# A change to a kernel

A Trainium2 kernel in raw Bass. Each change is traced through the code before it is run; then its result is given, and at the end why.

## The inputs

From the reference program:

~~~python
D_MODEL = 1024
BATCH = 1
SEQ = 512
DEPTH = 2
N_EVEN = (DEPTH + 1) // 2
N_ODD = DEPTH // 2
NORM_EPS = 1e-6
SSD_HEAD_DIM = 64
SSD_HEADS = 16
SSD_GROUPS = 2
SSD_HEADS_PER_GROUP = SSD_HEADS // SSD_GROUPS
SSD_STATE = 128
SSD_CHUNK = 128
CONV_WIDTH = 4
D_SSM = SSD_HEADS * SSD_HEAD_DIM
CONV_DIM = D_SSM + 2 * SSD_GROUPS * SSD_STATE
GLA_HEADS = 4
GLA_KEY_DIM = D_MODEL // 2
GLA_VAL_DIM = D_MODEL
GLA_HEAD_K = GLA_KEY_DIM // GLA_HEADS
GLA_HEAD_V = GLA_VAL_DIM // GLA_HEADS
GLA_GATE_RANK = 16
GLA_GATE_NORM = 16.0
GLA_CHUNK = 64
IN_SIZES = (D_SSM, CONV_DIM, SSD_HEADS, GLA_KEY_DIM, GLA_KEY_DIM, GLA_VAL_DIM, GLA_VAL_DIM, GLA_GATE_RANK)
IN_COLS = sum(IN_SIZES)
MIX_WIDTH = D_SSM + GLA_VAL_DIM
MLA_HEADS = 16
MLA_NOPE = 64
MLA_ROPE = 32
MLA_V = 64
MLA_Q_RANK = 384
MLA_KV_RANK = 256
ROPE_THETA = 10000.0
ATTN_BLOCK = 128
FFN_HIDDEN = -(-(8 * D_MODEL) // (3 * 256)) * 256
DEPTH_2 = 1
HG_HEADS = 8
HG_DK = 128
HG_DV = 128
HG_CHUNK = 64
RET_HEADS = 4
def setup_inputs(seed=0):
    out = dict(first_inputs(seed))
    for name, value in second_inputs(seed + 1).items():
        if name != "x":
            out[name + "_2"] = value
    return out
def setup_inputs(seed=0):
    import zlib
    import numpy as np
    out = dict(_drawn_inputs(seed))
    spreads = {}
    factors = {'ssd_norm': 2.933,
     'gla_norm': 3.985,
     'mix_norm_odd': 5.926,
     'q_lora_norm': 8.0,
     'kv_lora_norm': 6.973,
     'q_nope_norm': 8.0,
     'q_rope_norm': 8.0,
     'k_nope_norm': 8.0,
     'k_rope_norm': 8.0,
     'norm_mix_w_2': 3.226,
     'hg_norm_w_2': 24.043,
     'norm_ffn_w_2': 27.424,
     'final_norm_w_2': 7.752}
    for name, (base, spread) in spreads.items():
        noise = np.random.default_rng([zlib.crc32(name.encode()), seed]).standard_normal(out[name].shape)
        drawn = base * np.exp(spread * noise) if base else spread * noise
        out[name] = jnp.asarray(drawn.astype(out[name].dtype))
    for name, factor in factors.items():
        out[name] = (out[name] * factor).astype(out[name].dtype)
    return out
~~~

## The kernel

This version passes the check below. Parts that the changes do not touch are left out, as marked.

~~~python
import math
from contextlib import ExitStack, nullcontext
import numpy as np
import concourse.bass as bass
from concourse import mybir
F32 = mybir.dt.float32
F32R = mybir.dt.float32r
I32 = mybir.dt.int32
U32 = mybir.dt.uint32
ALU = mybir.AluOpType
ACT = mybir.ActivationFunctionType
AX = mybir.AxisListType
# ... lines 13 to 26 left out
        self.sem = ctx.enter_context(nc.semaphore(name))
        self.base = 0
    def at(self, n):
        return self.base + n
# ... lines 31 to 54 left out
    for name, top, low in (("q_sum_even", 1.5, 3.0), ("q_sum_odd", 3.0, 1.5)):
# ... lines 56 to 132 left out
        self.lo_done = tally("lo_done")
# ... lines 134 to 180 left out
        at, n = CONST_AT[name]
# ... lines 182 to 184 left out
    at = CONST_AT["ident"][0]
# ... lines 186 to 266 left out
    def low(self, dve, k):
        c = self.c
        dve.wait_ge(c.input_high.sem, c.input_high.at(k + 1))
        dve.scalar_tensor_tensor(c.h_lo[:, k, :], c.xT[:, k, :], self.weight(k), c.h_hi[:, k, :].bitcast(F32),
                                 ALU.mult, ALU.subtract).then_inc(c.input_low.sem, 1)
# ... lines 272 to 319 left out
    at = slice(SLOT, SLOT + width)
# ... lines 321 to 324 left out
    at = slice(SLOT, SLOT + width)
    pool.wait_ge(c.hi_done.sem, c.hi_done.at(2))
    pool.tensor_tensor(c.w_lo[:, at], c.ring[:, at], c.w_hi[:, at].bitcast(F32), ALU.subtract).then_inc(c.lo_done.sem, 1)
class Normal:
# ... lines 329 to 334 left out
        self.made, self.high, self.low, self.odd_low = c.normal_made, c.normal_high, c.normal_low, c.normal_odd_low
# ... lines 336 to 368 left out
        def low(k):
            dve.wait_ge(self.high.sem, self.high.at(k + 1))
            dve.tensor_tensor(self.lo(k), self.whole[:, k % 4, :], self.hi(k).bitcast(F32), ALU.subtract
                              ).then_inc(self.low.sem, 1)
# ... lines 373 to 385 left out
    def ready(self, pe, k):
        if k in self.BY_POOL:
            pe.wait_ge(self.odd_low.sem, self.odd_low.at(self.BY_POOL.index(k) + 1))
        else:
            pe.wait_ge(self.low.sem, self.low.at((0, 1, 2, 4, 6).index(k) + 1))
# ... lines 391 to 418 left out
        at = slice(s * SLOT, s * SLOT + piece.shape[1])
# ... lines 420 to 427 left out
        at = slice(k * P, (k + 1) * P)
# ... lines 429 to 851 left out
    def low(self, pool, m):
        c = self.c
        pool.wait_ge(c.hi_done.sem, c.hi_done.at(1 + m))
        pool.tensor_tensor(self.slot(c.w_lo, m), self.slot(c.ring, m), self.slot(c.w_hi, m).bitcast(F32), ALU.subtract
                           ).then_inc(c.lo_done.sem, 1)
# ... lines 857 to 906 left out
class FirstTiles:
# ... lines 908 to 924 left out
    def low(self, engine, k):
        engine.wait_ge(self.cut.sem, self.cut.at(k + 1))
        engine.tensor_tensor(self.lo(k), self.src(k), self.hi(k).bitcast(F32), ALU.subtract
                             ).then_inc((self.pool_lows if k in self.by_pool else self.lows).sem, 1)
    def products(self, pe, k, tiles=(0, 1)):
        c = self.c
        if k in self.by_pool:
            pe.wait_ge(self.pool_lows.sem, self.pool_lows.at(self.by_pool.index(k) + 1))
        else:
            pe.wait_ge(self.lows.sem, self.lows.at(self.by_vector.index(k) + 1))
        at = slice(k * P, (k + 1) * P)
# ... lines 936 to 1361 left out
def forget_attention(c, q, k, F, v, out, roots, gate, masks, masks_loaded, fill, first, block):
# ... lines 1363 to 1365 left out
    with ExitStack() as ctx:
# ... lines 1367 to 1401 left out
        with nullcontext(block):
# ... lines 1403 to 1563 left out
                        fill.silu_evicted(act, 3 + a)
                head_log(H - 4, 2)
                head_root(H - 4, 2)
                first.high(act, 0)
                keep_turn(H - 2)
                keep_turn(H - 1)
                outputs(H - 2)
                first.high(act, 1)
                outputs(H - 1)
                first.high(act, 2)
                first.high(act, 3)
                first.high(act, 4)
                sum_log(H - 2)
                sum_log(H - 1)
                head_root(H - 2, 2)
                for h in range(5, H):
                    first.high(act, h)
            @block.vector
            def _(dve):
                dve.sem_inc(c.bank_free.sem, 2)
                def decay(h, l):
                    if l == 0:
                        dve.wait_ge(diag_done.sem, diag_done.at(h + 1))
                        dve.tensor_tensor(q(h), q(h), F(h), ALU.mult).then_inc(q_made.sem, 1)
                        return
                    w = 2 ** (l - 1)
                    if l == 1:
                        dve.wait_ge(q_made.sem, q_made.at(h + 1))
                    else:
                        dve.wait_ge(moved.sem, moved.at(move(h, l - 1)))
                        dve.wait_ge(grown.sem, grown.at(growth(h, l - 1)))
                    if l <= MASKED:
                        dve.wait_ge(level_done.sem, level_done.at(level(h, l - 1)))
                    else:
                        dve.wait_ge(region_done.sem, region_done.at(region(h, l - 1)))
                    n = T // (2 * w)
                    by = products(h, w).rearrange("p (n x) -> p n x", x=2)
                    halves = lambda t: t.rearrange("p (n x w) -> p n x w", x=2, w=w)
                    for t, x in ((k(h), 0), (q(h), 1)):
                        dve.tensor_tensor(halves(t)[:, :, x, :], halves(t)[:, :, x, :],
                                          by[:, :, 1 - x].unsqueeze(2).broadcast_to([P, n, w]), ALU.mult).then_inc(moved.sem, 1)
                    dve.tensor_tensor(products(h, 2 * w), by[:, :, 0], by[:, :, 1], ALU.mult).then_inc(grown.sem, 1)
                def keep(h, l):
                    n = level(h, l) - 1
                    dve.wait_ge(level_done.sem, level_done.at(n + 1))
                    if n < 4:
                        dve.wait_ge(zeroed.sem, zeroed.at(1))
                        dve.wait_ge(masks_loaded.sem, masks_loaded.at(16))
                    if l == 0 and h >= 4:
                        dve.wait_ge(summed.sem, summed.at(h - 3))
                    masked(h, l, n % 2).then_inc(kept.sem, 1)
                def keep_base(h):
                    dve.wait_ge(region_done.sem, region_done.at(region(h, LV - 1)))
                    masked(h, MASKED, BASE[h % 2]).then_inc(base_kept.sem, 1)
                def masked(h, l, bank):
                    return dve.copy_predicated(A[:, h % 4, :].rearrange("p (n t) -> p n t", t=P),
                                               cut(masks, l).unsqueeze(1).broadcast_to([P, NCH, P]),
                                               c.ps[:, bank, :].rearrange("p (n t) -> p n t", t=P))
                def states(h):
                    if h >= 2:
                        dve.wait_ge(summed.sem, summed.at(h - 1))
                    dve.wait_ge(s_summed.sem, s_summed.at(h + 1))
                    for j in range(CARRY):
                        n = CARRY * h + j
                        bank = cut(c.ps[:, STATE[h], :], j)
                        if j:
                            dve.wait_ge(s_made.sem, s_made.at(n))
                            dve.scalar_tensor_tensor(S[:, h % 2, j, :], S[:, h % 2, j - 1, :], dec[:, h, j:j + 1], bank,
                                                     ALU.mult, ALU.add).then_inc(s_made.sem, 1)
                        else:
                            dve.tensor_copy(S[:, h % 2, 0, :], bank).then_inc(s_made.sem, 1)
                def last_gate(h):
                    dve.wait_ge(fill.curved.sem, fill.curved.at(h + 1))
                    dve.wait_ge(o_squared.sem, o_squared.at(h + 1))
                    dve.tensor_tensor(out(h), c.ps[:, OUT[h], :], gate(h), ALU.mult).then_inc(last_gated.sem, 1)
                def normal(h):
                    if h < H - 2:
                        dve.wait_ge(gated.sem, gated.at(h + 1))
                    else:
                        dve.wait_ge(last_gated.sem, last_gated.at(h - H + 3))
# ... lines 1644 to 1649 stand in the diff
                    for l in range(1, LV + 1):
                        for h in (a, a + 1):
                            if l <= MASKED:
                                keep(h, l - 1)
                            decay(h, l)
                            if l == LV:
                                keep_base(h)
                            if (h, l) == (H - 2, LV - 1):
                                normal(0)
                        if a and l in (2, 3):
# ... lines 1660 to 1665 stand in the diff
                normal(1)
                normal(2)
                first.low(dve, 1)
                last_gate(H - 2)
                normal(3)
                first.low(dve, 2)
                last_gate(H - 1)
                normal(4)
                first.low(dve, 3)
                normal(5)
                first.low(dve, 4)
                first.low(dve, 5)
                normal(6)
                normal(7)
                first.low(dve, 6)
                first.low(dve, 7)
            @block.gpsimd
            def _(pool):
                def gated_head(h):
                    pool.wait_ge(o_free.sem, o_free.at(h + 1))
                    pool.wait_ge(fill.curved.sem, fill.curved.at(h + 1))
                    pool.tensor_tensor(out(h), out(h), gate(h), ALU.mult).then_inc(gated.sem, 1)
                pool.sem_inc(c.lo_done.sem, 2)
# ... lines 1689 to 1700 stand in the diff
                gated_head(5)
                pool.wait_ge(base_kept.sem, base_kept.at(H))
                fill.low_both(pool)
    c.spend(1, zeroed)
    c.spend(H, diag_done, q_made, base_kept, turned, turn_kept, summed, o_squared, o_summed, o_log, o_rstd)
    c.spend(H - 2, sum_kept, o_free, gated)
    c.spend(2, last_gated)
    c.spend(H * MASKED, level_done, kept)
    c.spend(2 * H, region_done)
    c.spend(2 * H * LV, moved)
    c.spend(H * LV, grown)
    c.spend(H, s_summed)
    c.spend(CARRY * H, s_made)
    fill.close(direct=True, both=True)
class Decayed:
    def __init__(self, c, ctx, early, q, k, B):
        self.c, self.q, self.k, self.B = c, q, k, B
        self.across = c.sb(ctx, "k_across", [P, 4, T // 2])
        self.moved = c.sb(ctx, "moved", [P, 8, T])
        self.A = c.sb(ctx, "scores", [P, 2, T])
        self.later = c.sb(ctx, "later", [P, P], I32)
        self.dec = c.sb(ctx, "chunk_decay", [P, 4, NCH])
        self.E = c.sb(early, "decays", [P, 2, 2, T])
        self.gain = c.sb(early, "gains", [P, 3, 4, 8])
        tally = c.tally
        self.spread, self.grown, self.shrunk, self.gains_left, self.gains = (
            tally("spread"), tally("grown"), tally("shrunk"), tally("gains_left"), tally("gains"))
        self.decayed, self.carried, self.zeroed = tally("decayed"), tally("carried"), tally("zeroed")
    def kend(self, h):
        return self.moved[:, 2 * h, :]
    def qbegin(self, h):
        return self.moved[:, 2 * h + 1, :]
    def middles(self):
        return self.B[:].rearrange("p h (n w) -> p h n w", w=64)[:, :, :, 31]
    def vector(self, dve):
        B4 = self.B[:].rearrange("p h (j w) -> p h j w", w=P)
        mid = self.middles()
        def spread(h):
            if h >= 2:
                dve.wait_ge(self.decayed.sem, self.decayed.at(2 * (h - 1)))
            b = self.B[:, h, :].rearrange("p (n w) -> p n w", w=64)
            dve.tensor_tensor(self.E[:, h % 2, 0, :].rearrange("p (n w) -> p n w", w=64), b,
                              b[:, :, 31:32].broadcast_to([P, 8, 64]), ALU.subtract).then_inc(self.spread.sem, 1)
        def decay(h):
            q, k = self.q(h), self.k(h)
            dve.wait_ge(self.grown.sem, self.grown.at(h + 1))
            dve.scalar_tensor_tensor(q, q, 128.0 ** -0.5, self.E[:, h % 2, 1, :], ALU.mult, ALU.mult).then_inc(self.decayed.sem, 1)
            dve.wait_ge(self.shrunk.sem, self.shrunk.at(h + 1))
            dve.tensor_tensor(k, k, self.E[:, h % 2, 0, :], ALU.mult).then_inc(self.decayed.sem, 1)
        spread(0)
        spread(1)
        dve.tensor_tensor(self.gain[:, 0, :, :].rearrange("p h (j x) -> p h j x", x=2),
                          B4[:, :, :, P - 1].unsqueeze(3).broadcast_to([P, 4, NCH, 2]),
                          mid.rearrange("p h (j x) -> p h j x", x=2), ALU.subtract).then_inc(self.gains_left.sem, 1)
        dve.tensor_tensor(self.gain[:, 1, :, 0:4], mid[:, :, 1:8:2], mid[:, :, 0:8:2], ALU.subtract).then_inc(self.gains_left.sem, 1)
        dve.memset(self.A[:], 0.0).then_inc(self.zeroed.sem, 1)
        dve.tensor_copy(self.later[:], self.c.tri).then_inc(self.zeroed.sem, 1)
        for h in range(4):
            decay(h)
            if h + 2 < 4:
                spread(h + 2)
    def carry(self, dve):
        for h in range(4):
            def by(to, of, gain):
                n = gain.shape[1]
                dve.tensor_tensor(to.rearrange("p (n w) -> p n w", w=64), of, gain.unsqueeze(2).broadcast_to([P, n, 64]),
                                  ALU.mult).then_inc(self.carried.sem, 1)
            dve.wait_ge(self.decayed.sem, self.decayed.at(2 * h + 2))
            dve.wait_ge(self.gains.sem, self.gains.at(3))
            halves = self.k(h).rearrange("p (n w) -> p n w", w=64)
            by(self.kend(h), halves, self.gain[:, 0, h, :])
            by(self.across[:, h, :], halves[:, 0:8:2, :], self.gain[:, 1, h, 0:4])
            by(self.qbegin(h), self.q(h).rearrange("p (n w) -> p n w", w=64), self.gain[:, 2, h, :])
        dve.wait_ge(self.carried.sem, self.carried.at(12))
    def steps(self):
        def exps(h):
            def step(act):
                act.wait_ge(self.spread.sem, self.spread.at(h + 1))
                if h >= 2:
                    act.wait_ge(self.decayed.sem, self.decayed.at(2 * (h - 1)))
# ... lines 1781 to 2065 left out
    fill.close(direct=True, both=True)
# ... lines 2067 to 2071 left out
        self.low = c.sb(ctx, "gk_low", [P, 4, T])
# ... lines 2073 to 2103 left out
        c, low = self.c, self.low
# ... lines 2105 to 2268 left out
                    def low(p, m):
                            u, at = m % 2, slice((2 * (m % 2) + m // 2) * D, (2 * (m % 2) + m // 2 + 1) * D)
                            pool.wait_ge(c.hi_done.sem, c.hi_done.at(1 + m) + p * 4)
                            pool.tensor_tensor(c.w_lo[:, at], c.ring[:, u * SLOT:u * SLOT + D], c.w_hi[:, at].bitcast(F32),
                                               ALU.subtract).then_inc(c.lo_done.sem, 1)
# ... lines 2274 to 2422 left out
                def low(p):
                    at = slice(p % 2 * SLOT, p % 2 * SLOT + pieces[p].shape[1])
                    pool.wait_ge(c.hi_done.sem, c.hi_done.at(p + 1))
                    pool.tensor_tensor(c.w_lo[:, at], c.ring[:, at], c.w_hi[:, at].bitcast(F32), ALU.subtract
                                       ).then_inc(c.lo_done.sem, 1)
# ... lines 2428 to 3093 left out
    def low(self, dve, t):
        dve.wait_ge(self.high_made.sem, self.high_made.at(t + 1))
        dve.tensor_tensor(self.lo(t), self.whole[:, t % 4, :], self.hi(t).bitcast(F32), ALU.subtract
                          ).then_inc(self.low_made.sem, 1)
# ... lines 3098 to 3133 left out
    def low(self, dve, k):
        dve.wait_ge(self.high_made.sem, self.high_made.at(k + 1))
        dve.tensor_tensor(self.lo(k), self.a(k), self.hi(k).bitcast(F32), ALU.subtract).then_inc(self.low_made.sem, 1)
# ... lines 3137 to 3231 left out
LOW = -3e38
# ... lines 3233 to 3245 left out
def top16(dve, values, alt, out_v, out_i):
    return [lambda n: dve.max(out_v(n)[:, 0:8], values(n)),
            lambda n: dve.max_index(out_i(n)[:, 0:8], out_v(n)[:, 0:8], values(n)),
            lambda n: dve.match_replace(alt(n), out_v(n)[:, 0:8], values(n), LOW),
# ... lines 3250 to 3274 left out
def peer_stream(c, hh, hl, out):
    nc, d = c.nc, c.dram
    w = d["w_peer_q"]
    with ExitStack() as ctx:
# ... lines 3279 to 3356 left out
        with nc.Block() as block:
# ... lines 3358 to 3574 left out
                def low(m, i):
                    pool.wait_ge(c.hi_done.sem, c.hi_done.at(1) + m)
                    pool.tensor_tensor(at_slot(c.w_lo, i), at_slot(c.ring, i), at_slot(c.w_hi, i).bitcast(F32), ALU.subtract
                                       ).then_inc(c.lo_done.sem, 1)
# ... lines 3579 to 3733 left out
            def _(dve):
# ... lines 3735 to 3748 left out
                def choose(t):
                    ch.link(dve.tensor_copy(tf[:, t].rearrange("p m k -> p (m k)"), ti[:, t].rearrange("p m k -> p (m k)")))
                    def index(s):
                        return (tf[:, t].rearrange("p (h s) m -> p h s m", s=2)[:, :, s, :].unsqueeze(2)
                                .broadcast_to([P, 8, K16, K16]))
                    def pick(s):
                        return hot[:, s, :, :].rearrange("p (h k) m -> p h k m", k=K16)
                    Lanes(ch, 2).run([
# ... lines 3757 to 3762 left out
                        lambda s: dve.tensor_tensor(pick(s), pick(s), index(s), ALU.mult),
# ... lines 3764 to 3828 left out
                def low(n, i):
                    dve.wait_ge(weight_hi_done.sem, weight_hi_done.at(1) + n)
                    dve.tensor_tensor(weight_lo[:, i, :], act_in[:, i, :], weight_hi[:, i, :].bitcast(F32), ALU.subtract
                                      ).then_inc(weight_lo_done.sem, 1)
# ... lines 3833 to 4002 left out
~~~

## The check

Each version is built for the chip and then run in the instruction-level simulator with its race detector on. The run must end, and the outputs must be finite and agree with the reference within bounds. A version can fail by a data race, a semaphore race, a deadlock, NaN or inf, wrong values, a read of memory that it has not written, or a refusal by the build. The simulator fills memory that was never written with NaN and refuses most reads of bytes that still belong to an earlier tile.

## Change 1, to the kernel above

~~~diff
--- before.py
+++ after.py
@@ -1644,6 +1644,7 @@
                     dve.wait_ge(o_rstd.sem, o_rstd.at(h + 1))
                     first.normal(dve, h)
                 EVICT = ((0, 3), (0, 5), (0, 7), (2, 4), (2, 7), (4, 4), (4, 7), (6, 4))
+                LOW = ((0, 4), (0, 6), (2, 2), (2, 6), (4, 2), (4, 6))
                 for a in range(0, H, 2):
                     decay(a, 0)
                     decay(a + 1, 0)
@@ -1660,6 +1661,10 @@
                             states(a + l - 4)
                         if (a, l) in EVICT:
                             fill.evict(dve, EVICT.index((a, l)))
+                        if (a, l) in LOW:
+                            m = LOW.index((a, l)) + 2
+                            dve.wait_ge(c.lo_done.sem, c.lo_done.at(2 + m))
+                            fill.low(dve, m)
                 states(H - 2)
                 states(H - 1)
                 first.low(dve, 0)
@@ -1689,12 +1694,8 @@
                 pool.memset(A[:], 0.0).then_inc(zeroed.sem, 1)
                 fill.low(pool, 0)
                 fill.low(pool, 1)
-                for m in range(2, 6):
-                    fill.low(pool, m)
                 gated_head(0)
                 gated_head(1)
-                fill.low(pool, 6)
-                fill.low(pool, 7)
                 gated_head(2)
                 gated_head(3)
                 gated_head(4)
~~~

### Trace

1. Hunks in order.
 - Hunk 1 adds a table `LOW` of six `(a, l)` pairs, local to the vector block.
 - Hunk 2 makes the vector engine wait on `c.lo_done` and call `fill.low(dve, m)` at those pairs. This touches `c.ring`, `c.w_hi`, `c.w_lo`, `c.hi_done` and `c.lo_done`.
 - Hunk 3 removes `fill.low(pool, m)` for m = 2..5, and for 6 and 7, from the gpsimd block. `fill.low(pool, 0)`, `fill.low(pool, 1)`, the gated heads and `fill.low_both(pool)` stay.

2. Coverage. `m = LOW.index((a, l)) + 2` gives (0,4)→2, (0,6)→3, (2,2)→4, (2,6)→5, (4,2)→6, (4,6)→7. `for a in range(0, H, 2)` with H = 8 reaches a = 0, 2, 4. `EVICT` already uses l = 7, so `l` reaches 6. Each of the six removed pieces runs once, in ascending order. The total added to `lo_done` is unchanged, so a later base still fits.

3. Name. Does `LOW` shadow the module's `LOW = -3e38`? The assignment stands inside `def _(dve)` and is local there. `top16`, which uses the module value, is a module-level function and does not see it. Closed.

4. Semaphore values. `pool.sem_inc(c.lo_done.sem, 2)` gives 2, and pool lows 0 and 1 give 4. For m = 2 the vector engine waits for `at(4)`, which only those increments can meet; its own low then gives 5. m = 3 waits for 5, m = 4 for 6, and m = 7 for 9, leaving 10. Before low(m) the count can be no more than 2 + m unless `low_both` runs early. Does it? The pool first does `pool.wait_ge(base_kept.sem, base_kept.at(H))`. The eighth `base_kept` comes from `keep_base(7)` at (6, LV), after low(7) in the vector queue. The Trainium skill describes the VectorE queue as strict FIFO and an engine-attached update as firing on completion, so low(7) is counted first. The increments thus form one chain from pool to vector to pool.

5. Operands. `fill.low` is taken to be the printed `low(self, pool, m)` with `self.slot`; its argument is only an engine handle. It waits `c.hi_done.at(1 + m)`, then subtracts `w_hi` from `ring` into `w_lo`. The vector engine already performs the same form in `Normal.low`: two SBUF inputs, a `bitcast(F32)`, `ALU.subtract`. Slots are cut along the free dimension, as in `slice(s * SLOT, ...)`, and the partition start is not altered. PSUM is not touched, so no bank conflict arises from the new instructions.

6. Data order. Reads of `ring` and `w_hi` for piece m follow `hi_done.at(1 + m)`, the same wait the pool used. The overwrite of `w_lo` in slot m % 2 needs piece m-2's product finished. That order was not given by pool program order: the pool had only the `hi_done` wait before its write too, and the same wait stands here. An extra ordering is added by `lo_done.at(2 + m)`. The code making the high parts is left out.

7. Cycle check, vector against PE. Does any vector wait before low(m) need product m? `fill.evict(dve, ...)` for m = 2 is at (0,7), after low at (0,4). The others are: evict 3 at (2,4) after low (0,6), evict 4 at (2,7) after (2,2), evict 5 at (4,4) after (2,6), evict 6 at (4,7) after (4,2), evict 7 at (6,4) after (4,6). Every low precedes its own evict. In the other direction, the high part of m may need product m-2 finished. Evict m-2 lies before low m each time: (0,3)<(0,4), (0,5)<(0,6), (0,7)<(2,2), (2,4)<(2,6), (2,7)<(4,2), (4,4)<(4,6). No cycle shows among these lines.

8. Remaining deadlock question. `dve.sem_inc(c.bank_free.sem, 2)` suggests two product banks, so PE could issue product 2 after evict 0 at (0,3). If PE queued it ahead of a level matmul needed by `keep(0, 3)` or `keep(1, 3)` in the (0,4) trip, low(2) would never be reached. The same concerns where the scalar engine makes the high part relative to its own work. Those deciding lines are in 1403 to 1563 and are left out. The visible spacing leaves two or more levels between each low and its evict.

9. Pool side. With the lows gone, `gated_head(0)` follows low(1) and keeps its waits on `o_free` and `fill.curved`. `curved` depends on evictions, and these now depend on vector lows that do not wait for the pool beyond lows 0 and 1. `normal(h)`, which waits on `gated`, first runs at (6, LV-1), after every low. No new cycle. The memset of `A` still signals `zeroed` first.

10. Weighing. Counts, coverage, operand legality and the increment chain close. The riskiest new access is the vector write of `c.w_lo` at (0,4), closed for data by `hi_done.at(1 + m)` and for the count by `dve.wait_ge(c.lo_done.sem, c.lo_done.at(2 + m))`. The only open danger is a deadlock through unseen PE or scalar order. The printed lines point to a pass.

Verdict before the run: it passes the check (chance of passing: 75 in 100).

### Result

The version passed the check.

## Why change 1 passed

A near version failed with a semaphore race:

~~~text
SemaphoreRace: DVE (I-11164) increments semaphore 110:lo_done from 248 to 249 and is not ordered after SP (I-10089)'s wait for it >= 248, which can be met by Pool (I-11674) (incremented it to 248) and also by this update: on hardware the wait may pass after either.
~~~

From that version to this one:

~~~diff
--- before.py
+++ after.py
@@ -1663,5 +1663,7 @@
                             fill.evict(dve, EVICT.index((a, l)))
                         if (a, l) in LOW:
-                            fill.low(dve, LOW.index((a, l)) + 2)
+                            m = LOW.index((a, l)) + 2
+                            dve.wait_ge(c.lo_done.sem, c.lo_done.at(2 + m))
+                            fill.low(dve, m)
                 states(H - 2)
                 states(H - 1)
~~~

The weak place is the handover of `c.lo_done` from Pool to the vector engine. Pool adds 2 with `pool.sem_inc(c.lo_done.sem, 2)`, then one each for lows 0 and 1. The vector engine adds the fifth count, for m = 2.

In the near version `fill.low(dve, LOW.index((a, l)) + 2)` had no wait on Pool's counts. The message reports an SP wait for >= 248 that Pool's increment to 248 can meet, and also the DVE update from 248 to 249. These are likely Pool's low(1) and the vector engine's low(2), with base 244: 244 + 2 + 1 + 1 = 248. SP's wait itself is not printed.

The message and the repair together give the rule: an update that could also meet a wait must be ordered after that wait, or after the updates that already meet it; otherwise the wait may pass after either.

`dve.wait_ge(c.lo_done.sem, c.lo_done.at(2 + m))` closes this. For m = 2 it demands base + 4, so both Pool lows are counted before the vector engine adds. A wait for 248 is then already met without the vector update. Later lows demand base + 5 to base + 9, each the count left by the low before. `fill.low_both(pool)` stays behind `base_kept.at(H)`, whose last increment is issued in the vector queue after low(7).

The trace in hindsight. The forecast was right. Step 4 decided it: the wait at base + 4 follows Pool's 2 + 1 + 1, and the counts run to base + 10, which recounts correctly. It did not name SP as the waiter at risk; the near run supplies that.



Step 4's last link, low(7) counted before `low_both`, was drawn from the strict FIFO queue and updates on completion, an inference. Step 5 guessed which `low` is `fill.low`; the near message at least shows DVE incrementing `lo_done`. Steps 6 and 8 rested on left-out lines for PE, the high parts and slot reuse. The pass settles the deadlock doubt of step 8 in the simulator; a chip is not run.

To carry over. To carry over: when part of a series of increments on one shared semaphore moves to another engine, check that the new engine's update is ordered after the updates that already meet a wait (here by waiting for the exact count left by the old one before it adds), or that it adds only after the waits that its update could also meet, even if the data waits are already complete.
